# A change to a kernel

A Trainium2 kernel in raw Bass. Each change is traced through the code before it is run; then its result is given, and at the end why.

## The inputs

From the reference program:

~~~python
D_MODEL = 1024
BATCH = 1
SEQ = 1024
DEPTH = 1
DEC_BATCH = 8
DEC_SEQ = 4
PAST_LEN = 4096
PAGE_SIZE = 128
HEAD_DIM = 64
A_HEADS = 4
A_QK = 2 * HEAD_DIM
A_VDIM = 2 * HEAD_DIM
A_WIDTH = A_HEADS * A_VDIM
B_HEADS = 8
B_WIDTH = B_HEADS * HEAD_DIM
MIX_WIDTH = A_WIDTH + B_WIDTH
DILATIONS = ((128, 1), (512, 4), (2048, 16))
B_WINDOW = 2048
COL_SPLITS = (A_HEADS * A_QK, A_HEADS * A_QK, A_WIDTH, B_WIDTH, B_WIDTH, B_WIDTH)
IN_COLS = 2 * A_HEADS * A_QK + A_WIDTH + 3 * B_WIDTH
Q_BLOCK = 128
PEER_HEADS = 8
N_KEYS = 128
N_EXPERTS = N_KEYS * N_KEYS
PEER_TOPK = 16
D_KEY = 128
PEER_BLOCK = 128
RMS_EPS = 1e-6
NEG_INF = -1e30
kernel_name = 'hymba_diffattn_dilated_peer_step'
_drawn_inputs = setup_inputs
def setup_inputs(seed: int = 0) -> dict:
    key = jax.random.key(seed)
    ks = jax.random.split(key, 24)
    f32 = jnp.float32
    n_pages = PAST_LEN // PAGE_SIZE
    n_used = DEC_BATCH * n_pages
    n_phys = n_used + max(1, n_used // 4)
    buf = min(B_WINDOW, PAST_LEN)
    def nrm(k, shape, scale):
        return jax.random.normal(k, shape, f32) * scale
    def gain(k, n):
        return 1.0 + nrm(k, (DEPTH, n), 0.05)
    page_table = jax.random.permutation(ks[4], n_phys)[:n_used].reshape(DEC_BATCH, n_pages).astype(jnp.int32)
    return {
        'x_prompt': nrm(ks[0], (BATCH, SEQ, D_MODEL), 1.0),
        'x_sample': nrm(ks[1], (DEC_BATCH, DEC_SEQ, D_MODEL), 1.0),
        'cache_a_k': nrm(ks[2], (DEPTH, n_phys, PAGE_SIZE, A_HEADS, A_QK), 1.0),
        'cache_a_v': nrm(ks[3], (DEPTH, n_phys, PAGE_SIZE, A_HEADS, A_VDIM), 1.0),
        'page_table': page_table,
        'state_b_k': nrm(ks[5], (DEPTH, DEC_BATCH, buf, B_HEADS, HEAD_DIM), 1.0),
        'state_b_v': nrm(ks[6], (DEPTH, DEC_BATCH, buf, B_HEADS, HEAD_DIM), 1.0),
        'norm1_g': gain(ks[7], D_MODEL),
        'w_in': nrm(ks[8], (DEPTH, D_MODEL, IN_COLS), D_MODEL ** -0.5),
        'qnorm_a': gain(ks[9], HEAD_DIM),
        'knorm_a': gain(ks[10], HEAD_DIM),
        'lambda_q1': nrm(ks[11], (DEPTH, HEAD_DIM), 0.1),
        'lambda_k1': nrm(ks[12], (DEPTH, HEAD_DIM), 0.1),
        'lambda_q2': nrm(ks[13], (DEPTH, HEAD_DIM), 0.1),
        'lambda_k2': nrm(ks[14], (DEPTH, HEAD_DIM), 0.1),
        'subln_g': gain(ks[15], A_VDIM),
        'qnorm_b': gain(ks[16], HEAD_DIM),
        'knorm_b': gain(ks[17], HEAD_DIM),
        'w_out': nrm(ks[18], (DEPTH, MIX_WIDTH, D_MODEL), MIX_WIDTH ** -0.5),
        'norm2_g': gain(ks[19], D_MODEL),
        'peer_wq': nrm(ks[20], (DEPTH, D_MODEL, PEER_HEADS * D_KEY), D_MODEL ** -0.5),
        'peer_subkeys': nrm(ks[21], (DEPTH, PEER_HEADS, 2, N_KEYS, D_KEY // 2), (D_KEY // 2) ** -0.5),
        'peer_u': nrm(ks[22], (DEPTH, N_EXPERTS, D_MODEL), D_MODEL ** -0.5),
        'peer_v': nrm(ks[23], (DEPTH, N_EXPERTS, D_MODEL), 0.25),
    }
def setup_inputs(seed=0):
    import zlib
    import numpy as np
    out = dict(_drawn_inputs(seed))
    spreads = {}
    factors = {'qnorm_b': 4.096}
    for name, (base, spread) in spreads.items():
        noise = np.random.default_rng([zlib.crc32(name.encode()), seed]).standard_normal(out[name].shape)
        drawn = base * np.exp(spread * noise) if base else spread * noise
        out[name] = __import__('jax').numpy.asarray(drawn.astype(out[name].dtype))
    for name, factor in factors.items():
        out[name] = (out[name] * factor).astype(out[name].dtype)
    return out
~~~

## The kernel

This version passes the check below. Parts that the changes do not touch are left out, as marked.

~~~python
from contextlib import ExitStack
import numpy as np
import concourse.bass as bass
from concourse import mybir
F32 = mybir.dt.float32
F32R = mybir.dt.float32r
BF16 = mybir.dt.bfloat16
I32 = mybir.dt.int32
U32 = mybir.dt.uint32
ALU = mybir.AluOpType
ACT = mybir.ActivationFunctionType
AX_X = mybir.AxisListType.X
P = 128
D = 1024
KD = D // P
SEQ = 1024
DB, DQ = 8, 4
NS = DB * DQ
NT = SEQ + NS
TILES = -(-NT // P)
TP = TILES * P
COLS = 3072
SEG = 512
NSEG = COLS // SEG
HD = 64
EPS = 1e-6
NEG = -1e30
# ... lines 28 to 33 stand in the diff
    if not isinstance(value, int) or value > 0:
        eng.wait_ge(sem, value)
def turns(eng, n, body):
    body(0)
    if n > 1:
        with eng.Fori(1, n) as i:
            body(i)
# ... lines 41 to 59 left out
def project(nc, io, sems, ident, bank):
    with ExitStack() as ctx:
        def sb(name, shape, dt=F32):
            return ctx.enter_context(nc.sbuf_tensor(name, shape, dt))
        KH = KD // 2
        w_raw = sb("w_raw", [P, 2, KH, SEG])
        w = [[sb(f"w_{part}{r}", [P, 2, KH, SEG], F32R) for part in ("hi", "lo")] for r in range(2)]
        xn = sb("xn_T", [P, KD, TP])
        x = [[sb(f"x_{part}{r}", [P, KD, P], F32R) for part in ("hi", "lo")] for r in range(3)]
# ... lines 69 to 74 left out
        qkT = [sb(f"qk_T{r}", [P, 4, P]) for r in range(3)]
# ... lines 76 to 87 left out
        x_loaded = [sems(f"x_loaded{r}") for r in range(2)]
# ... lines 89 to 91 left out
        x_hi, x_lo = sems("x_hi_ready"), sems("x_lo_ready")
# ... lines 93 to 99 left out
        QK, K, V = (0, 1, 3, 4), (1, 4), (2, 5)
# ... lines 101 to 113 left out
        def tiles(eng, c, body, between=lambda half: None):
# ... lines 115 to 149 left out
                def store(m, slot):
                    r = ds(tile(m, slot) * P, P)
                    if c in V:
                        sp.wait_ge(h_ready, step(c, m, slot) + 1)
                        sp.dma_start(io["va" if c == 2 else "vb"][r, :], h[slot][:, :]).then_inc(h_stored[slot], 16)
                    else:
                        sp.wait_ge(qkT_ready, nth(c, m, slot) + 1)
                        if c in K:
                            sp.dma_start(io["ka" if c == 1 else "kb"][r, :], hn[slot][:, :]).then_inc(hn_stored[slot], 16)
                        at = 4 * QK.index(c)
                        sp.dma_start(io["qkT"][at:at + 4, :, r].rearrange("b p t -> p b t"), qkT[slot][:, :, :]).then_inc(qkT_stored[slot], 16)
# ... lines 161 to 181 left out
            def products(c, m, slot):
                pe.wait_ge(x_lo, step(c, m, slot) + 1)
                since(pe, h_ready, step(c, m, slot) - 1)
                for k in range(KD):
                    if k % KH == 0:
                        pe.wait_ge(w_lo, 2 * c + k // KH + 1)
                    for a, b in ((0, 0), (0, 1), (1, 0)):
                        ins = nc.tensor.matmul(bank[:, slot, :], x[slot][a][:, k, :], w[c % 2][b][:, k // KH, k % KH, :],
                                               start=(k == 0 and a == b), stop=(k == KD - 1 and a == 1))
                ins.then_inc(made, 1)
# ... lines 192 to 201 left out
                def body(m, slot):
                    products(c, m, slot)
                    t = to_prepare(c, m, slot, 2)
                    if t is not None:
                        transpose_x(t)
                    last = before(c, m, slot)
                    if last and last[0] in QK:
                        transpose_qk(*last)
# ... lines 210 to 260 left out
                def body(m, slot):
                    split_x(c, m, slot)
                    last = before(c, m, slot)
                    if last and last[0] in QK:
                        norm_qk(*last)
                    t = to_prepare(c, m, slot, 1)
                    if t is not None:
                        gain_xT(t)
                    t = to_prepare(c, m, slot, 2)
                    if t is not None:
                        scale_x(t, t % 2)
# ... lines 272 to 326 left out
QT = SEQ // P
NB = 2
def lambda_column(nc, io, sems, out):
    with ExitStack() as ctx:
        def sb(name, shape):
            return ctx.enter_context(nc.sbuf_tensor(name, shape, F32))
        lams = sb("lams", [P, 2, 2, HD])
        prod = sb("lam_prod", [P, 2, HD])
        dots = sb("lam_dots", [P, 2])
# ... lines 336 to 361 left out
def attend_prompt(nc, io, sems, ident, bank, neg_lam, mixer):
    a = mixer == "a"
    with ExitStack() as ctx:
        def sb(name, shape, dt=F32):
            return ctx.enter_context(nc.sbuf_tensor(f"{name}_{mixer}", shape, dt))
        def sem(name):
            return sems(f"{name}_{mixer}")
        MW = 1 if a else 2
# ... lines 370 to 382 left out
        gate = sb("gate", [P, 2 * NB * QT])
        loaded = [sem(f"pr_loaded{u}") for u in range(NB)]
# ... lines 385 to 388 left out
        step = sem("pr_step")
        w_ready = sem("w_ready")
        wT_in_psum = sem("wT_in_psum")
        wT_ready = sem("wT_ready")
# ... lines 393 to 398 stand in the diff
        TURN_GROUPS = NB * MW * sum(GROUPS)
        first_q, first_k = (0, 4) if a else (8, 12)
        v_rows = io["va"] if a else io["vb"]
# ... lines 402 to 405 left out
        def _(sp):
            sp.wait_ge(zeroed, 2 * NB)
            def load(turn, u):
                qt = io["qkT"][ds(turn * NB + (first_q + u), 1), :, 0:SEQ]
                for m in range(2):
                    half = slice(m * HD, (m + 1) * HD)
# ... lines 412 to 418 left out
            def store(turn, n):
                u, i = n // QT, n % QT
                sp.wait_ge(o_ready, turn * TURN_TILES + (n + 1))
                sp.dma_start(io["mix"][i * P:(i + 1) * P, ds(turn * (NB * P) + ((0 if a else SEG) + u * P), P)],
                             o[:, n % 2, :]).then_inc(o_stored[n % 2], 16)
            def turn_of(turn):
                for n in range(TURN_TILES):
                    store(turn, n)
                    if n % QT == QT - 1:
                        load(turn + 1, n // QT)
# ... lines 429 to 436 left out
        def _(pool):
# ... lines 438 to 443 stand in the diff
                u, i = n // QT, n % QT
                for m in range(2):
                    since(pe, s_biased, turn * (2 * TURN_TILES) + max(0, 2 * n + m - 1))
                    for c in range(0, (i + 1) * P, 512):
                        width = min(512, (i + 1) * P - c)
# ... lines 449 to 466 left out
            def weigh_values(turn, n):
                u, i = n // QT, n % QT
                since(pe, o_ready, turn * TURN_TILES + max(0, n - 1))
                width = P // MW
# ... lines 471 to 568 left out
            def turn_of(turn):
                exps(turn, 0)
                for n in range(TURN_TILES):
                    take_weights_T(turn, n)
                    if n + 1 < TURN_TILES:
                        exps(turn, n + 1)
            turns(act, TURNS, turn_of)
PR = P // 4
def attend_sample(nc, io, sems, ident, bank, neg_lam, mixer):
    a = mixer == "a"
    with ExitStack() as ctx:
        def sb(name, shape, dt=F32):
            return ctx.enter_context(nc.sbuf_tensor(f"{name}_s{mixer}", shape, dt))
        def sem(name):
            return sems(f"{name}_s{mixer}")
        TILES_OF = [4] * (PAGES // 4) if a else [2, 2, 2, 1]
# ... lines 585 to 590 left out
        width = SEG // heads
# ... lines 592 to 611 left out
        coef = sb("coef", [P, 1])
# ... lines 613 to 615 left out
        gate = sb("gate", [P, C + 1])
# ... lines 617 to 684 left out
            def store(b):
                pool.wait_ge(o_ready, b + 1)
                pool.dma_start(io["mix"][ds(b * DQ + SEQ, DQ), (0 if a else SEG):(SEG if a else D)], o[:, :]).then_inc(o_stored, 16)
# ... lines 688 to 759 left out
            def turn_of(b):
                for c in range(C):
                    scores(b + 1, c)
                    if c == LAG - 1:
                        transpose_exps(b)
                    if c >= LAG:
                        values(b, c - LAG)
                for c in range(C - LAG, C):
                    values(b, c)
                fold(b)
# ... lines 770 to 823 left out
            def turn_of(b):
                scale_output(b)
                blocks(b + 1)
                for c in range(C + 1):
                    bias_scores(b + 1, c)
                take_output(b)
# ... lines 830 to 850 left out
            def turn_of(b):
                take_exps_T(b)
                exps(b + 1)
            turns(act, DB - 1, turn_of)
            take_exps_T(DB - 1)
PH = 8
TOPK = 16
PICKS = PH * TOPK
def mix_and_route(nc, io, sems, ident, bank):
    with ExitStack() as ctx:
        def sb(name, shape, dt=F32):
            return ctx.enter_context(nc.sbuf_tensor(name, shape, dt))
# ... lines 863 to 865 left out
        iota = sb("iota_sb", [P, P])
# ... lines 867 to 879 left out
        hT = sb("h_T", [P, KD, P])
        xr = sb("h_scaled", [P, D])
        x2T = sb("x2_T", [P, KD, P])
# ... lines 883 to 886 left out
        at = sb("best_at", [P, 2 * PH, TOPK], U32)
# ... lines 888 to 898 left out
        picks = sb("picks", [P, 3, PH, TOPK])
        picksT = sb("picks_T", [P, 3, TP])
        gate = sb("gate4", [P, 24])
# ... lines 902 to 905 left out
        x_loaded = sems("x4_loaded")
# ... lines 907 to 935 left out
        picks_ready = sems("picks_ready")
# ... lines 937 to 942 stand in the diff
            sp.dma_start(g2T[:, :], io["g2"]).then_inc(consts_loaded, 16)
            sp.dma_start(subln[:, :], io["subln"]).then_inc(consts_loaded, 16)
            sp.wait_ge(zeroed, 1)
            for c in range(2):
                half = slice(c * HD, (c + 1) * HD)
# ... lines 948 to 953 left out
            def turn_of(t):
                sp.wait_ge(mT_in_psum, t * 2 + 2)
                sp.dma_start(m_rows[:, :], io["mix"][ds(t * P + P, P), :]).then_inc(m_loaded, 16)
                sp.wait_ge(h_ready, t + 1)
                sp.wait_ge(hT_ready, t * 2 + 2)
                sp.wait_ge(x2T_ready, t * 2 + 2)
# ... lines 960 to 966 stand in the diff
            sp.wait_ge(x2T_stored, 16 * TILES)
            sp.dma_start(io["hT"][:, :, (TILES - 1) * P:TP].rearrange("k p t -> p k t"), hT[:, :, :]).then_inc(hT_stored, 16)
            for n, cols in ((TILES - 1, slice(0, TP - P)), (TILES, slice(TP - P, TP))):
                sp.wait_ge(picksT_ready, n)
# ... lines 971 to 976 stand in the diff
# ... lines 977 to 1033 left out
        def _(act):
# ... lines 1035 to 1042 left out
            def front(t):
                for b in range(2):
                    act.wait_ge(mT_in_psum, t * 2 + b + 1)
                    dst = mT[:, 4 * b:4 * b + 4, :].rearrange("p k t -> p (k t)")
                    if b == 0:
                        nc.scalar.activation(dst, bank[:, b, :], ACT.Copy, scale=subln[:, 0:1]).then_inc(mT_ready, 1)
                    else:
                        nc.scalar.copy(dst, bank[:, b, :]).then_inc(mT_ready, 1)
                act.wait_ge(h_ready, t + 1)
                nc.scalar.activation(sq[:, :], h[:, :], ACT.Square, accum_out=hss[:, :]).then_inc(hss_ready, 1)
                act.wait_ge(hss_ready, t + 1)
# ... lines 1054 to 1059 stand in the diff
                    act.wait_ge(hT_in_psum, t * 2 + b + 1)
                    nc.scalar.copy(hT[:, 4 * b:4 * b + 4, :].rearrange("p k t -> p (k t)"), bank[:, b, :]).then_inc(hT_ready, 1)
# ... lines 1062 to 1090 left out
            def turn_of(t):
                front(t + 1)
                selection(t)
# ... lines 1094 to 1107 left out
        def _(dve):
            S_STEPS = 18
            def norm_mixed(t):
# ... lines 1111 to 1113 left out
                m4 = m_rows[:, 0:SEG].rearrange("p (h e) -> p h e", h=4)
                nc.vector.tensor_tensor(m4, m4, orstd[:, :].unsqueeze(2).broadcast_to([P, 4, P]), ALU.mult).then_inc(m_ready, 1)
            def add_residual(t):
# ... lines 1117 to 1122 stand in the diff
                nc.vector.reciprocal(hrstd[:, :], hstd[:, :]).then_inc(hrstd_ready, 1)
            def top16(n, src, rest, vals, idx, s, t, last_read):
# ... lines 1125 to 1127 left out
                for half in range(2):
                    part = slice(8 * half, 8 * half + 8)
# ... lines 1130 to 1145 left out
            def selection(t, s):
# ... lines 1147 to 1166 left out
                dve.wait_ge(s_step, now())
# ... lines 1168 to 1173 stand in the diff
                        onehot[c][:, :, :, :], side_f[:, c, :, :].unsqueeze(3).broadcast_to([P, PH, TOPK, TOPK]),
                        iota[:, 0:TOPK].unsqueeze(1).unsqueeze(1).broadcast_to([P, PH, TOPK, TOPK]),
                        ALU.is_equal).then_inc(place_equal, 1)
# ... lines 1177 to 1200 left out
            def turn_of(t):
                norm_mixed(t + 1)
                parts = iter((None, add_residual, invert_norm))
                for _ in selection(t, Steps()):
                    part = next(parts, None)
                    if part:
                        part(t + 1)
            turns(dve, TILES - 1, turn_of)
            for _ in selection(TILES - 1, Steps()):
                pass
# ... lines 1211 to 1228 stand in the diff
        gated_ready = sems("gated_ready")
# ... lines 1230 to 1340 stand in the diff
        h_loaded = sems("h5_loaded")
# ... lines 1342 to 1344 left out
        gelu_done = sems("gelu_done")
        weighed = sems("weighed")
        coef_hi, coef_lo = sems("coef_hi_ready"), sems("coef_lo_ready")
# ... lines 1348 to 1354 stand in the diff
            a_part(0, 0)
# ... lines 1356 to 1368 left out
        def _(sp):
            def load_gates(n, i):
                full = io["gates"][:, 0:PIECES * P * HALF].rearrange("p (q i t) -> p q (i t)", q=PIECES, i=P)
                sp.dma_start(g[n][:, 0:PIECES * HALF].rearrange("p (q t) -> p q t", q=PIECES),
                             full[:, :, ds(i * HALF, HALF)]).then_inc(g_loaded[n], 16)
                sp.dma_start(g[n][:, PIECES * HALF:], io["gates"][:, ds(i * REST + PIECES * P * HALF, REST)]).then_inc(g_loaded[n], 16)
            sp.dma_start(u_raw[0][:, :], io["u"][0, :, :]).then_inc(u_loaded[0], 16)
# ... lines 1376 to 1382 stand in the diff
                    if isinstance(s, int) and i == P - 1:
# ... lines 1384 to 1388 left out
            def load_v(s, r):
                if isinstance(s, int) and s == SUPER - 1:
                    return
                for j in range(BLK):
                    sp.wait_ge(v_lo, s * BLK + (j + 1))
                    sp.dma_start(v_raw[j][:, :], io["v"][:, ds(s * BLK + (BLK + j), 1), :].rearrange("p a d -> p (a d)")).then_inc(v_loaded[j], 16)
            pipeline(sp, load, load_v)
# ... lines 1396 to 1417 stand in the diff
                for j in range(BLK):
                    pe.wait_ge(u_hi, s * BLK + (j + 1))
                    pe.wait_ge(u_lo, s * BLK + (j + 1))
                    for c in range(TC):
                        n = j * TC + c
# ... lines 1423 to 1429 stand in the diff
            def outputs(s, r):
                pe.wait_ge(coef_lo, s * BLK + BLK)
                pe.wait_ge(v_lo, s * BLK + BLK)
# ... lines 1433 to 1443 left out
        def _(act):
            def split_u(i, j):
                act.wait_ge(u_loaded[j], 8 * i + (16 - 8 * j))
                since(act, a_in_psum, (i - 1) * TC)
                nc.scalar.copy(u[j][0][:, :], u_raw[j][:, :]).then_inc(u_hi, 1)
            def split_v(s):
                for j in range(BLK):
# ... lines 1451 to 1456 stand in the diff
                for j in range(BLK):
                    i = s * BLK + j
                    if not (isinstance(s, int) and i == P - 1):
                        split_u(i + 1, (j + 1) % BLK)
                    since(act, coef_lo, i - 1)
# ... lines 1462 to 1468 stand in the diff
        @block.vector
        def _(dve):
            def rest(out, raw, hi, ready):
# ... lines 1472 to 1475 left out
            def split_v(s):
                for j in range(BLK):
                    dve.wait_ge(v_hi, s * BLK + (j + 1))
                    rest(v[j][1][:, :], v_raw[j][:, :], v[j][0][:, :], v_lo)
# ... lines 1480 to 1485 stand in the diff
                for j in range(BLK):
# ... lines 1487 to 1513 stand in the diff
def build(nc, io, phases=9):
    with ExitStack() as ctx:
        bank = ctx.enter_context(nc.psum_tensor("banks", [P, 8, 512], F32))
# ... lines 1517 to 1520 left out
            def sems(name):
                own.append(nc.alloc_semaphore(name=name))
                return own[-1]
# ... lines 1524 to 1534 left out
            phase(attend_sample, ident, bank, neg_lam, "b")
# ... lines 1536 to 1542 stand in the diff
def slopes(n):
    return 2.0 ** (-8.0 * np.arange(1, n + 1) / n)
# ... lines 1545 to 1547 left out
def shape_constants():
# ... lines 1549 to 1553 left out
    new = np.arange(DQ)
# ... lines 1555 to 1577 left out
def lay_out(inp):
# ... lines 1579 to 1584 left out
    rows = state_rows()
    tiles_b = len(rows) // P
    kb = a["state_b_k"][0][:, rows].reshape(DB, tiles_b, P, 4, P)
    vb = a["state_b_v"][0][:, rows].reshape(DB, tiles_b, P, SEG)
    m = {
# ... lines 1590 to 1596 left out
        "cache_v": a["cache_a_v"][0].reshape(n_phys, P, SEG),
        "page_table": a["page_table"].reshape(1, -1),
        "win_k": c(kb.transpose(0, 4, 1, 3, 2)).reshape(DB, P, tiles_b * SEG),
# ... lines 1600 to 1613 stand in the diff
    nc = bacc.Bacc("TRN2", target_bir_lowering=False, num_devices=1)
    arrays = lay_out(inputs)
    io = {}
    for name, arr in arrays.items():
        io[name] = nc.dram_tensor(f"in_{name}", arr.shape, mybir.dt.from_np(arr.dtype), kind="ExternalInput").ap()
    for name, shape in OUTS.items():
        io[name] = nc.dram_tensor(f"out_{name}", shape, F32, kind="ExternalOutput").ap()
    for name, shape in SCRATCH.items():
        io[name] = nc.dram_tensor(f"scratch_{name}", shape, F32).ap()
# ... lines 1623 to 1629 stand in the diff
    (kbp, _), (vbp, _) = new("kb", HD), new("vb", HD)
    window = (1, DB, STATE, 8, HD)
    return (y[:SEQ].reshape(1, SEQ, D), y[SEQ:].reshape(DB, DQ, D), kap, vap, kas, vas,
            kbp, vbp, o["win_k_out"].reshape(window), o["win_v_out"].reshape(window))
~~~

## The check

Each version is built for the chip and then run in the instruction-level simulator with its race detector on. The run must end, and the outputs must be finite and agree with the reference within bounds. A version can fail by a data race, a semaphore race, a deadlock, NaN or inf, wrong values, a read of memory that it has not written, or a refusal by the build. The simulator fills memory that was never written with NaN and refuses most reads of bytes that still belong to an earlier tile.

## Change 1, to the kernel above

~~~diff
--- before.py
+++ after.py
@@ -28,6 +28,9 @@
 PAST, PAGE, STATE = 4096, 128, 2048
 PAGES = PAST // PAGE
 LAM_INIT = 0.8 - 0.6
+GT = 3
+D0 = GT * P
+ND = NT - D0
 DILATIONS = ((128, 1), (512, 4), (2048, 16))
 ds = bass.ds
 def since(eng, sem, value):
@@ -393,6 +396,7 @@
         o_in_psum = sem("o_in_psum")
         o_ready = sem("o_ready")
         o_stored = [sem(f"o_stored{par}") for par in range(2)]
+        window_moved = sem("window_moved")
         TURNS = UNITS // NB
         TURN_TILES = NB * QT
         GROUPS = [-(-(i + 1) // 4) for i in range(QT)]
@@ -438,6 +442,15 @@
             for u in range(NB):
                 for m in range(2):
                     nc.gpsimd.memset(q[u][(1 - m) * HD:(2 - m) * HD, m, :], 0.0).then_inc(zeroed, 1)
+            state, out, new = ("state_k", "win_k_out", "kb") if a else ("state_v", "win_v_out", "vb")
+            move = (STATE - DQ) * SEG
+            src, dst = (io[x].rearrange("b s c -> b (s c)") for x in (state, out))
+            pool.dma_start(dst[:, move:], io[new][SEQ:NT, :].rearrange("(b q) c -> b (q c)", q=DQ)).then_inc(window_moved, 16)
+            for b in range(DB):
+                pool.wait_ge(window_moved, 16 * (b + 1))
+                pool.dma_start(dst[b, 0:move].rearrange("(a c) -> a c", a=64),
+                               src[b, DQ * SEG:].rearrange("(a c) -> a c", a=64)).then_inc(window_moved, 16)
+            pool.wait_ge(window_moved, 16 * (DB + 1))
         @block.tensor
         def _(pe):
             def scores(turn, n):
@@ -937,6 +950,8 @@
         picks_in_psum = sems("picks_in_psum")
         picksT_ready = sems("picksT_ready")
         picksT_stored = sems("picksT_stored")
+        h_rows_stored, xr_rows_stored = sems("h_rows_stored"), sems("xr_rows_stored")
+        picks_rows_stored = sems("picks_rows_stored")
         block = ctx.enter_context(nc.Block())
         @block.sync
         def _(sp):
@@ -960,7 +975,14 @@
                 sp.dma_start(x_rows[:, :], io["x"][ds(t * P + P, P), :]).then_inc(x_loaded, 16)
                 sp.dma_start(io["hT"][:, :, ds(t * P, P)].rearrange("k p t -> p k t"), hT[:, :, :]).then_inc(hT_stored, 16)
                 sp.dma_start(io["x2T"][:, :, ds(t * P, P)].rearrange("k p t -> p k t"), x2T[:, :, :]).then_inc(x2T_stored, 16)
+                sp.dma_start(io["h_rows"][ds(t * P, P), :], h[:, :]).then_inc(h_rows_stored, 16)
+                sp.dma_start(io["xr_rows"][ds(t * P, P), :], xr[:, :]).then_inc(xr_rows_stored, 16)
+                if not (isinstance(t, int) and t == 0):
+                    sp.wait_ge(picks_ready, t)
+                    sp.dma_start(io["picks_rows"][ds(t * P - P, P), :], picks[:, :, :, :].rearrange("p c h s -> p (c h s)")).then_inc(picks_rows_stored, 16)
             turns(sp, TILES - 1, turn_of)
+            sp.wait_ge(picks_ready, TILES - 1)
+            sp.dma_start(io["picks_rows"][(TILES - 2) * P:(TILES - 1) * P, :], picks[:, :, :, :].rearrange("p c h s -> p (c h s)")).then_inc(picks_rows_stored, 16)
             sp.wait_ge(hT_ready, 2 * TILES)
             sp.wait_ge(x2T_ready, 2 * TILES)
             sp.dma_start(io["x2T"][:, :, (TILES - 1) * P:TP].rearrange("k p t -> p k t"), x2T[:, :, :]).then_inc(x2T_stored, 16)
@@ -971,6 +993,9 @@
                 sp.dma_start(io["picksT"][:, :, cols], picksT[:, :, cols]).then_inc(picksT_stored, 16)
             sp.wait_ge(hT_stored, 16 * TILES)
             sp.wait_ge(picksT_stored, 32)
+            sp.wait_ge(h_rows_stored, 16 * (TILES - 1))
+            sp.wait_ge(xr_rows_stored, 16 * (TILES - 1))
+            sp.wait_ge(picks_rows_stored, 16 * (TILES - 1))
         @block.tensor
         def _(pe):
             def front(t):
@@ -1054,6 +1079,7 @@
                 nc.scalar.activation(hstd[:, :], hss[:, :], ACT.Sqrt, bias=eps[:, :], scale=1.0 / D).then_inc(hstd_ready, 1)
                 act.wait_ge(hrstd_ready, t + 1)
                 since(act, x2T_in_psum, t * 2)
+                since(act, xr_rows_stored, t * 16)
                 nc.scalar.activation(xr[:, :], h[:, :], ACT.Copy, scale=hrstd[:, 0:1]).then_inc(xr_ready, 1)
                 since(act, hT_stored, t * 16)
                 for b in range(2):
@@ -1117,6 +1143,7 @@
                 dve.wait_ge(h_in_psum, t + 1)
                 dve.wait_ge(x_loaded, t * 16 + 16)
                 since(dve, hT_in_psum, t * 2)
+                since(dve, h_rows_stored, t * 16)
                 nc.vector.tensor_tensor(h[:, :], bank[:, 2:4, :].rearrange("p b c -> p (b c)"), x_rows[:, :], ALU.add).then_inc(h_ready, 1)
             def invert_norm(t):
                 dve.wait_ge(hstd_ready, t + 1)
@@ -1168,6 +1195,7 @@
                 nc.vector.tensor_copy(side_f[:, :, :, :].rearrange("p c h s -> p (c h s)"),
                                       side[:, :, :, :].rearrange("p c h s -> p (c h s)")).then_inc(s_step, s.up())
                 since(dve, picks_in_psum, t)
+                since(dve, picks_rows_stored, 0 if isinstance(t, int) and t == 0 else 16 * t)
                 dve.wait_ge(s_step, now())
                 for c in range(2):
                     nc.vector.tensor_tensor(
@@ -1211,18 +1239,18 @@
 E_GROUP = 8
 RING = 4
 HALF = P // 2
-PIECES = NT // HALF
-REST = NT % HALF
+PIECES = ND // HALF
+REST = ND % HALF
 def spread_gates(nc, io, sems, bank, x2):
     with ExitStack() as ctx:
         def sb(name, shape, dt=F32):
             return ctx.enter_context(nc.sbuf_tensor(name, shape, dt))
         iota = sb("iota5", [P, P])
-        picksT = sb("picks_T5", [P, 3, TP])
+        picksT = sb("picks_T5", [P, 3, ND])
         row1 = [sb(f"onehot_i1_{r}", [P, E_GROUP, P]) for r in range(RING)]
         row2 = [sb(f"gated_i2_{r}", [P, E_GROUP, P]) for r in range(RING)]
         stage = [sb(f"stage{r}", [P, P * HALF]) for r in range(2)]
-        gate = sb("gate5", [P, P // E_GROUP])
+        x2_raw = sb("x2_raw", [P, ND])
         picks_loaded = sems("picks_loaded")
         places_ready = sems("places_ready")
         plain_ready = sems("plain_ready")
@@ -1230,111 +1258,108 @@
         rows_used = sems("rows_used")
         staged = sems("staged")
         stored = [sems(f"stage_stored{r}") for r in range(2)]
-        x2_raw = sb("x2_raw", [P, NT])
         x_loaded = sems("x5_loaded")
         x_hi, x_lo = sems("x2_hi_ready"), sems("x2_lo_ready")
+        GROUPS = ND // E_GROUP
         PER_PIECE = HALF // E_GROUP
-        PER_TURN = 2 * PER_PIECE
-        assert PIECES // 2 == KD
+        X_EVERY = GROUPS // KD
+        def split_here(g):
+            return g // X_EVERY if g % X_EVERY == 2 and g // X_EVERY < KD else None
         block = ctx.enter_context(nc.Block())
-        def tiles(eng, body):
-            turns(eng, PIECES // 2, lambda t: body(t, PER_TURN))
-            body(PIECES // 2, REST // E_GROUP)
         @block.sync
         def _(sp):
             sp.dma_start(iota[:, :], io["iota"]).then_inc(picks_loaded, 16)
-            sp.dma_start(picksT[:, :, :], io["picksT"]).then_inc(picks_loaded, 16)
-            sp.dma_start(x2_raw[:, :], io["x2T"][0, :, 0:NT]).then_inc(x_loaded, 16)
-            def load_x(t):
-                sp.wait_ge(x_lo, t + 1)
-                sp.dma_start(x2_raw[:, :], io["x2T"][ds(t + 1, 1), :, 0:NT].rearrange("a p t -> (a p) t")).then_inc(x_loaded, 16)
-            def store(t):
-                for r in range(2):
-                    sp.wait_ge(staged, t * PER_TURN + (r + 1) * PER_PIECE)
-                    sp.dma_start(io["gates"][:, ds(t * (2 * P * HALF) + r * (P * HALF), P * HALF)],
-                                 stage[r][:, :]).then_inc(stored[r], 16)
-            def turn_of(t):
-                load_x(t)
-                store(t)
-            turns(sp, KD - 1, turn_of)
-            store(KD - 1)
-            sp.wait_ge(staged, PIECES * PER_PIECE + REST // E_GROUP)
-            sp.dma_start(io["gates"][:, PIECES * P * HALF:], stage[0][:, 0:P * REST]).then_inc(stored[0], 16)
-            sp.wait_ge(stored[0], 16 * (PIECES // 2 + 1))
-            sp.wait_ge(stored[1], 16 * (PIECES // 2))
+            sp.dma_start(picksT[:, :, :], io["picksT"][:, :, D0:NT]).then_inc(picks_loaded, 16)
+            sp.dma_start(x2_raw[:, :], io["x2T"][0, :, D0:NT]).then_inc(x_loaded, 16)
+            pieces = [(q, HALF) for q in range(PIECES)] + ([(PIECES, REST)] if REST else [])
+            k = 1
+            for q, width in pieces:
+                done = q * PER_PIECE + width // E_GROUP
+                while k < KD and (k - 1) * X_EVERY + 2 < done:
+                    sp.wait_ge(x_lo, k)
+                    sp.dma_start(x2_raw[:, :], io["x2T"][k, :, D0:NT]).then_inc(x_loaded, 16)
+                    k += 1
+                sp.wait_ge(staged, done)
+                sp.dma_start(io["gates"][:, q * P * HALF:q * P * HALF + P * width],
+                             stage[q % 2][:, 0:P * width]).then_inc(stored[q % 2], 16)
+            for r in range(2):
+                sp.wait_ge(stored[r], 16 * len(pieces[r::2]))
         @block.vector
         def _(dve):
             dve.wait_ge(picks_loaded, 32)
-            def one_hots(t, groups):
-                for g in range(groups):
-                    since(dve, rows_used, t * PER_TURN + (g - RING + 1))
-                    toks = ds(t * P + g * E_GROUP, E_GROUP)
-                    nc.vector.memset(gate[:, g:g + 1], 0.0)
-                    if g == 2 and groups == PER_TURN:
-                        dve.wait_ge(x_hi, t + 1)
-                        nc.vector.tensor_tensor(x2[1][:, ds(t, 1), :].rearrange("p a t -> p (a t)"), x2_raw[:, :],
-                                                x2[0][:, ds(t, 1), :].rearrange("p a t -> p (a t)").bitcast(F32),
-                                                ALU.subtract).then_inc(x_lo, 1)
-                    for c, row, ready in ((1, row2, plain_ready), (0, row1, places_ready)):
-                        nc.vector.tensor_tensor(row[g % RING][:, :, :], iota[:, :].unsqueeze(1).broadcast_to([P, E_GROUP, P]),
-                                                picksT[:, c, toks].unsqueeze(2).broadcast_to([P, E_GROUP, P]),
-                                                ALU.is_equal).then_inc(ready, 1)
-            tiles(dve, one_hots)
+            for g in range(GROUPS):
+                since(dve, rows_used, g - RING + 1)
+                toks = slice(g * E_GROUP, (g + 1) * E_GROUP)
+                k = split_here(g)
+                if k is not None:
+                    dve.wait_ge(x_hi, k + 1)
+                    nc.vector.tensor_tensor(x2[1][:, k, :], x2_raw[:, :], x2[0][:, k, :].bitcast(F32),
+                                            ALU.subtract).then_inc(x_lo, 1)
+                for c, row, ready in ((1, row2, plain_ready), (0, row1, places_ready)):
+                    nc.vector.tensor_tensor(row[g % RING][:, :, :], iota[:, :].unsqueeze(1).broadcast_to([P, E_GROUP, P]),
+                                            picksT[:, c, toks].unsqueeze(2).broadcast_to([P, E_GROUP, P]),
+                                            ALU.is_equal).then_inc(ready, 1)
         @block.gpsimd
         def _(pool):
             pool.wait_ge(picks_loaded, 32)
-            def gated(t, groups):
-                for g in range(groups):
-                    pool.wait_ge(plain_ready, t * PER_TURN + (g + 1))
-                    toks = ds(t * P + g * E_GROUP, E_GROUP)
-                    nc.gpsimd.tensor_tensor(row2[g % RING][:, :, :], row2[g % RING][:, :, :],
-                                            picksT[:, 2, toks].unsqueeze(2).broadcast_to([P, E_GROUP, P]),
-                                            ALU.mult).then_inc(gated_ready, 1)
-            tiles(pool, gated)
+            for g in range(GROUPS):
+                pool.wait_ge(plain_ready, g + 1)
+                toks = slice(g * E_GROUP, (g + 1) * E_GROUP)
+                nc.gpsimd.tensor_tensor(row2[g % RING][:, :, :], row2[g % RING][:, :, :],
+                                        picksT[:, 2, toks].unsqueeze(2).broadcast_to([P, E_GROUP, P]),
+                                        ALU.mult).then_inc(gated_ready, 1)
         @block.tensor
         def _(pe):
-            def products(t, groups):
-                for g in range(groups):
-                    pe.wait_ge(places_ready, t * PER_TURN + (g + 1))
-                    pe.wait_ge(gated_ready, t * PER_TURN + (g + 1))
-                    since(pe, staged, t * PER_TURN + max(0, g - 3))
-                    for j in range(E_GROUP):
-                        ins = nc.tensor.matmul(bank[:, 2 * (g % 4) + j // 4, (j % 4) * P:(j % 4 + 1) * P],
-                                               row1[g % RING][:, j, :], row2[g % RING][:, j, :], start=True, stop=True)
-                    ins.then_inc(rows_used, 1)
-            tiles(pe, products)
+            for g in range(GROUPS):
+                pe.wait_ge(places_ready, g + 1)
+                pe.wait_ge(gated_ready, g + 1)
+                since(pe, staged, g - 3)
+                for j in range(E_GROUP):
+                    ins = nc.tensor.matmul(bank[:, 2 * (g % 4) + j // 4, (j % 4) * P:(j % 4 + 1) * P],
+                                           row1[g % RING][:, j, :], row2[g % RING][:, j, :], start=True, stop=True)
+                ins.then_inc(rows_used, 1)
         @block.scalar
         def _(act):
-            def take_products(t, groups):
-                if groups == PER_TURN:
-                    act.wait_ge(x_loaded, t * 16 + 16)
-                    nc.scalar.copy(x2[0][:, ds(t, 1), :].rearrange("p a t -> p (a t)"), x2_raw[:, :]).then_inc(x_hi, 1)
-                width = HALF if groups == PER_TURN else REST
-                for g in range(groups):
-                    r, at = g // PER_PIECE, g % PER_PIECE * E_GROUP
-                    act.wait_ge(rows_used, t * PER_TURN + (g + 1))
-                    if at == 0:
-                        since(act, stored[r], t * 16)
-                    src = bank[:, 2 * (g % 4):2 * (g % 4) + 2, :].rearrange("p b (t i) -> p i (b t)", i=P)
-                    dst = stage[r][:, 0:P * width].rearrange("p (i t) -> p i t", i=P)
-                    nc.scalar.copy(dst[:, :, at:at + E_GROUP], src).then_inc(staged, 1)
-            tiles(act, take_products)
+            for g in range(GROUPS):
+                k = split_here(g)
+                if k is not None:
+                    act.wait_ge(x_loaded, k * 16 + 16)
+                    nc.scalar.copy(x2[0][:, k, :], x2_raw[:, :]).then_inc(x_hi, 1)
+                q, at = g // PER_PIECE, g % PER_PIECE * E_GROUP
+                width = HALF if q < PIECES else REST
+                act.wait_ge(rows_used, g + 1)
+                if at == 0:
+                    since(act, stored[q % 2], 16 * (q // 2))
+                src = bank[:, 2 * (g % 4):2 * (g % 4) + 2, :].rearrange("p b (t i) -> p i (b t)", i=P)
+                dst = stage[q % 2][:, 0:P * width].rearrange("p (i t) -> p i t", i=P)
+                nc.scalar.copy(dst[:, :, at:at + E_GROUP], src).then_inc(staged, 1)
 BLK = 2
 SUPER = P // BLK
-TC = 3
-CH = NT // TC
+TC = 2
+CH = ND // TC
 def run_experts(nc, io, sems, bank, x2):
     with ExitStack() as ctx:
         def sb(name, shape, dt=F32):
             return ctx.enter_context(nc.sbuf_tensor(name, shape, dt))
-        yT = sb("y_T", [P, KD, NT])
+        yT = sb("y_T", [P, KD, ND])
         u_raw = [sb(f"u_raw{j}", [P, KD * P]) for j in range(BLK)]
         u = [[sb(f"u_{part}{j}", [P, KD * P], F32R) for part in ("hi", "lo")] for j in range(BLK)]
         v_raw = [sb(f"v_raw{j}", [P, D]) for j in range(BLK)]
         v = [[sb(f"v_{part}{j}", [P, D], F32R) for part in ("hi", "lo")] for j in range(BLK)]
-        g = [sb(f"gates{j}", [P, NT]) for j in range(BLK)]
-        w = [sb(f"gelu{j}", [P, NT]) for j in range(BLK)]
-        coef = [[[sb(f"coef_{part}{r}{j}", [P, NT], F32R) for part in ("hi", "lo")] for j in range(BLK)] for r in range(2)]
+        g = [sb(f"gates{j}", [P, ND]) for j in range(BLK)]
+        w = [sb(f"gelu{j}", [P, ND]) for j in range(BLK)]
+        coef = [[[sb(f"coef_{part}{r}{j}", [P, ND], F32R) for part in ("hi", "lo")] for j in range(BLK)] for r in range(2)]
+        PK = P // SUPER
+        UNITS_S = PK * GT
+        picks = sb("picks_tok", [P, GT, 3, P])
+        expert = sb("expert_tok", [P, GT, P], U32)
+        x_tok = sb("x_tok", [P, GT, D])
+        y_tok = sb("y_tok", [P, GT, D])
+        u_tok = [sb(f"u_tok{r}", [P, D]) for r in range(GT)]
+        v_tok = [sb(f"v_tok{r}", [P, D]) for r in range(GT)]
+        dots = [sb(f"dots{r}", [P, PK, GT]) for r in range(2)]
+        share = sb("share", [P, PK, GT])
+        gate = sb("gate6", [P, 1 + UNITS_S])
         u_loaded = [sems(f"u_loaded{j}") for j in range(BLK)]
         g_loaded = [sems(f"g_loaded{j}") for j in range(BLK)]
         v_loaded = [sems(f"v_loaded{j}") for j in range(BLK)]
@@ -1348,7 +1373,15 @@
         y_in_psum = sems("y_in_psum")
         y_added = sems("y_added")
         y_stored = sems("y_stored")
-        window_moved = sems("window_moved")
+        tok_loaded = sems("tok_loaded")
+        tok_step = sems("tok_step")
+        experts_ready = sems("experts_ready")
+        u_tok_loaded = [sems(f"u_tok_loaded{r}") for r in range(GT)]
+        v_tok_loaded = [sems(f"v_tok_loaded{r}") for r in range(GT)]
+        dotted = sems("dotted")
+        dots_gelu = sems("dots_gelu")
+        share_ready = sems("share_ready")
+        v_tok_added = sems("v_tok_added")
         AN, YN = BLK * TC, KD * TC
         block = ctx.enter_context(nc.Block())
         def pipeline(eng, a_part, y_part):
@@ -1376,7 +1409,7 @@
             sp.dma_start(v_raw[0][:, :], io["v"][:, 0, :]).then_inc(v_loaded[0], 16)
             sp.dma_start(v_raw[1][:, :], io["v"][:, 1, :]).then_inc(v_loaded[1], 16)
             load_gates(0, 0)
-            sp.dma_start(yT[:, :, :], io["hT"][:, :, 0:NT].rearrange("k p t -> p k t")).then_inc(h_loaded, 16)
+            sp.dma_start(yT[:, :, :], io["hT"][:, :, D0:NT].rearrange("k p t -> p k t")).then_inc(h_loaded, 16)
             def load(s, r):
                 for j in range(BLK):
                     i, n = s * BLK + j, (j + 1) % BLK
@@ -1396,22 +1429,32 @@
             for k in range(KD):
                 sp.wait_ge(y_added, SUPER * YN - (KD - 1 - k) * TC)
                 sp.dma_start(io["yT"][k, :, :], yT[:, k, :]).then_inc(y_stored, 16)
-            sp.wait_ge(y_stored, 16 * KD)
+            sp.wait_ge(v_tok_added, SUPER * UNITS_S)
+            sp.dma_start(io["y_rows"].rearrange("(n p) d -> p n d", p=P), y_tok[:, :, :]).then_inc(y_stored, 16)
+            sp.wait_ge(y_stored, 16 * (KD + 1))
         @block.gpsimd
         def _(pool):
-            move = (STATE - DQ) * SEG
-            pool.wait_ge(h_loaded, 16)
-            n = 0
-            for state, out, new in (("state_k", "win_k_out", "kb"), ("state_v", "win_v_out", "vb")):
-                src, dst = (io[x].rearrange("b s c -> b (s c)") for x in (state, out))
-                pool.dma_start(dst[:, move:], io[new][SEQ:NT, :].rearrange("(b q) c -> b (q c)", q=DQ)).then_inc(window_moved, 16)
-                for b in range(DB):
-                    n += 1
-                    pool.wait_ge(window_moved, 16 * n)
-                    pool.dma_start(dst[b, 0:move].rearrange("(a c) -> a c", a=64),
-                                   src[b, DQ * SEG:].rearrange("(a c) -> a c", a=64)).then_inc(window_moved, 16)
-                n += 1
-                pool.wait_ge(window_moved, 16 * n)
+            rows = slice(0, D0)
+            pool.dma_start(picks[:, :, :, :].rearrange("p n c k -> p n (c k)"),
+                           io["picks_rows"][rows, :].rearrange("(n p) c -> p n c", p=P)).then_inc(tok_loaded, 16)
+            pool.dma_start(u_tok[0][:, :], io["g2_row"].partition_broadcast(P).rearrange("p a d -> p (a d)")).then_inc(tok_loaded, 16)
+            pool.dma_start(x_tok[:, :, :], io["xr_rows"][rows, :].rearrange("(n p) d -> p n d", p=P)).then_inc(tok_loaded, 16)
+            pool.dma_start(y_tok[:, :, :], io["h_rows"][rows, :].rearrange("(n p) d -> p n d", p=P)).then_inc(tok_loaded, 16)
+            def fetch(table, buf, n, loaded):
+                k, tile = n // GT, n % GT
+                pool.indirect_dma_start(
+                    out=buf[tile][:, :], out_offset=None, in_=io[table],
+                    in_offset=bass.IndirectOffsetOnAxis(ap=expert[:, tile, k:k + 1], axis=0)).then_inc(loaded[tile], 16)
+            pool.wait_ge(experts_ready, 1)
+            for n in range(P * GT):
+                since(pool, dotted, n - GT + 1)
+                fetch("u_rows", u_tok, n, u_tok_loaded)
+                if n >= UNITS_S:
+                    since(pool, v_tok_added, n - UNITS_S - GT + 1)
+                    fetch("v_rows", v_tok, n - UNITS_S, v_tok_loaded)
+            for n in range(P * GT - UNITS_S, P * GT):
+                since(pool, v_tok_added, n - GT + 1)
+                fetch("v_rows", v_tok, n, v_tok_loaded)
         @block.tensor
         def _(pe):
             def activations(s, r):
@@ -1423,7 +1466,7 @@
                         since(pe, gelu_done, s * AN + (n - 3))
                         for k in range(KD):
                             for a, b in ((0, 0), (0, 1), (1, 0)):
-                                ins = nc.tensor.matmul(bank[:, (AN * r + n) % 4, 0:CH], u[j][a][:, k * P:(k + 1) * P],
+                                ins = nc.tensor.matmul(bank[:, n % 4, 0:CH], u[j][a][:, k * P:(k + 1) * P],
                                                        x2[b][:, k, c * CH:(c + 1) * CH], start=(k == 0 and a == b),
                                                        stop=(k == KD - 1 and a == 1))
                         ins.then_inc(a_in_psum, 1)
@@ -1451,6 +1494,9 @@
                     act.wait_ge(v_loaded[j], s * 16 + 16)
                     since(act, y_in_psum, s * YN)
                     nc.scalar.copy(v[j][0][:, :], v_raw[j][:, :]).then_inc(v_hi, 1)
+            def gelu_dots(s, r):
+                act.wait_ge(dotted, s * UNITS_S + UNITS_S)
+                nc.scalar.activation(dots[r][:, :, :], dots[r][:, :, :], ACT.Gelu).then_inc(dots_gelu, 1)
             def gelus(s, r):
                 if not (isinstance(s, int) and s == 0):
                     split_v(s - 1)
@@ -1462,7 +1508,11 @@
                     for c in range(TC):
                         n = j * TC + c
                         act.wait_ge(a_in_psum, s * AN + (n + 1))
-                        nc.scalar.activation(w[j][:, c * CH:(c + 1) * CH], bank[:, (AN * r + n) % 4, 0:CH], ACT.Gelu).then_inc(gelu_done, 1)
+                        nc.scalar.activation(w[j][:, c * CH:(c + 1) * CH], bank[:, n % 4, 0:CH], ACT.Gelu).then_inc(gelu_done, 1)
+                    act.wait_ge(weighed, i + 1)
+                    since(act, y_in_psum, s * YN - YN)
+                    nc.scalar.copy(coef[r][j][0][:, :], w[j][:, :]).then_inc(coef_hi, 1)
+                gelu_dots(s, r)
             split_u(0, 0)
             pipeline(act, gelus, lambda s, r: None)
             split_v(SUPER - 1)
@@ -1480,6 +1530,26 @@
             def coef_rest(i, r, j):
                 dve.wait_ge(coef_hi, i + 1)
                 rest(coef[r][j][1][:, :], w[j][:, :], coef[r][j][0][:, :], coef_lo)
+            def dot(s, r, n):
+                k, tile = n // GT, n % GT
+                dve.wait_ge(u_tok_loaded[tile], s * (16 * PK) + 16 * (k + 1))
+                since(dve, dots_gelu, s - 1)
+                nc.vector.memset(gate[:, 1 + n:2 + n], 0.0)
+                nc.vector.tensor_tensor_reduce(u_tok[tile][:, :], u_tok[tile][:, :], x_tok[:, tile, :], 1.0, 0.0, ALU.mult, ALU.add,
+                                               dots[r][:, k, tile:tile + 1]).then_inc(dotted, 1)
+            def shares(s, r):
+                dve.wait_ge(dots_gelu, s + 1)
+                since(dve, v_tok_added, s * UNITS_S)
+                nc.vector.tensor_tensor(share[:, :, :], dots[r][:, :, :],
+                                        picks[:, :, 2, ds(s * PK, PK)].rearrange("p n k -> p k n"), ALU.mult).then_inc(share_ready, 1)
+                dve.wait_ge(share_ready, s + 1)
+            def add_tok(s, n):
+                k, tile = n // GT, n % GT
+                dve.wait_ge(v_tok_loaded[tile], s * (16 * PK) + 16 * (k + 1))
+                since(dve, v_tok_added, s * UNITS_S + (n - GT + 1))
+                out = y_tok[:, tile, :]
+                nc.vector.scalar_tensor_tensor(out, v_tok[tile][:, :], share[:, k, tile:tile + 1], out,
+                                               ALU.mult, ALU.add).then_inc(v_tok_added, 1)
             def weigh(s, r):
                 if not (isinstance(s, int) and s == 0):
                     split_v(s - 1)
@@ -1487,27 +1557,41 @@
                     i = s * BLK + j
                     if not (isinstance(s, int) and i == P - 1):
                         split_u(i + 1, (j + 1) % BLK)
+                    for n in range(j * UNITS_S // BLK, (j + 1) * UNITS_S // BLK):
+                        dot(s, r, n)
                     dve.wait_ge(gelu_done, s * AN + (j + 1) * TC)
                     dve.wait_ge(g_loaded[j], s * 32 + 32)
                     nc.vector.tensor_tensor(w[j][:, :], w[j][:, :], g[j][:, :], ALU.mult).then_inc(weighed, 1)
-                    dve.wait_ge(weighed, i + 1)
-                    since(dve, y_in_psum, s * YN - YN)
-                    nc.vector.tensor_copy(coef[r][j][0][:, :], w[j][:, :]).then_inc(coef_hi, 1)
-                    if j < BLK - 1 or (isinstance(s, int) and s == 0):
-                        coef_rest(i, r, j)
+                    if j:
+                        coef_rest(i - 1, r, j - 1)
+                if isinstance(s, int) and s == 0:
+                    coef_rest(BLK - 1, r, BLK - 1)
             def add(s, r):
+                last = isinstance(s, int) and s == SUPER - 1
                 since(dve, y_added, s * YN)
+                shares(s, r)
+                done = 0
                 for n in range(YN):
                     k, c = n // TC, n % TC
                     dve.wait_ge(y_in_psum, s * YN + (n + 1))
                     out = yT[:, k, c * CH:(c + 1) * CH]
                     nc.vector.tensor_tensor(out, out, bank[:, 4 + n % 4, 0:CH], ALU.add).then_inc(y_added, 1)
-                    if n == 2 and not (isinstance(s, int) and s == SUPER - 1):
+                    if n == 2 and not last:
                         coef_rest(s * BLK + (2 * BLK - 1), 1 - r, BLK - 1)
+                    while done < UNITS_S * (n + 1) // YN:
+                        add_tok(s, done)
+                        done += 1
             def add_last(s, r):
                 if isinstance(s, int) and s == SUPER - 1:
                     split_v(s)
                 add(s, r)
+            dve.wait_ge(tok_loaded, 64)
+            nc.vector.scalar_tensor_tensor(expert[:, :, :], picks[:, :, 0, :], float(P), picks[:, :, 1, :],
+                                           ALU.mult, ALU.add).then_inc(tok_step, 1)
+            for tile in range(GT):
+                nc.vector.tensor_tensor(x_tok[:, tile, :], x_tok[:, tile, :], u_tok[0][:, :], ALU.mult).then_inc(tok_step, 1)
+            dve.wait_ge(tok_step, 1 + GT)
+            nc.vector.memset(gate[:, 0:1], 0.0).then_inc(experts_ready, 1)
             split_u(0, 0)
             dve.wait_ge(h_loaded, 16)
             pipeline(dve, weigh, add_last)
@@ -1536,7 +1620,7 @@
         if phases >= 4:
             phase(mix_and_route, ident, bank)
             with ExitStack() as later:
-                x2 = [later.enter_context(nc.sbuf_tensor(f"x2_{part}", [P, KD, NT], F32R)) for part in ("hi", "lo")]
+                x2 = [later.enter_context(nc.sbuf_tensor(f"x2_{part}", [P, KD, ND], F32R)) for part in ("hi", "lo")]
                 phase(spread_gates, bank, x2)
                 if phases >= 5:
                     phase(run_experts, bank, x2)
@@ -1600,14 +1684,15 @@
         "win_v": c(vb.transpose(0, 2, 1, 3)).reshape(DB, P, tiles_b * SEG),
         "state_k": a["state_b_k"].reshape(DB, STATE, SEG), "state_v": a["state_b_v"].reshape(DB, STATE, SEG),
         "sub_keys": c(a["peer_subkeys"][0].transpose(1, 3, 0, 2)).reshape(P, 8, P),
+        "u_rows": a["peer_u"][0], "v_rows": a["peer_v"][0], "g2_row": a["norm2_g"],
         "u": c(a["peer_u"][0].reshape(P, P, KD, P).transpose(1, 3, 2, 0)).reshape(P, P, KD * P),
         "v": a["peer_v"][0].reshape(P, P, D),
     }
     m.update(shape_constants())
     return m
 OUTS = {"ka": (TP, SEG), "va": (TP, SEG), "kb": (TP, SEG), "vb": (TP, SEG),
-        "win_k_out": (DB, STATE, SEG), "win_v_out": (DB, STATE, SEG), "yT": (KD, P, NT)}
-SCRATCH = {"qkT": (16, P, TP), "mix": (TP, D), "picksT": (P, 3, TP), "gates": (P, P * NT), "hT": (KD, P, TP), "x2T": (KD, P, TP)}
+        "win_k_out": (DB, STATE, SEG), "win_v_out": (DB, STATE, SEG), "yT": (KD, P, ND), "y_rows": (D0, D)}
+SCRATCH = {"qkT": (16, P, TP), "mix": (TP, D), "picksT": (P, 3, TP), "gates": (P, P * ND), "h_rows": (TP, D), "xr_rows": (TP, D), "picks_rows": (TP, 3 * P), "hT": (KD, P, TP), "x2T": (KD, P, TP)}
 def kernel(**inputs):
     import concourse.bacc as bacc
     from concourse.bass_utils import run_bass_kernel_spmd as run
@@ -1623,7 +1708,7 @@
     build(nc, io)
     got = run(nc, [{f"in_{k}": v for k, v in arrays.items()}], core_ids=[0]).results[0]
     o = {name: np.asarray(got[f"out_{name}"]) for name in OUTS}
-    y = o["yT"].reshape(D, NT).T
+    y = np.concatenate([o["y_rows"], o["yT"].reshape(D, ND).T])
     new = lambda name, width: (o[name][:SEQ].reshape(1, 1, SEQ, -1, width),
                                o[name][SEQ:NT].reshape(1, DB, DQ, -1, width))
     (kap, kas), (vap, vas) = new("ka", P), new("va", P)
~~~

### Trace

1. The diff, in order.
 - Constants: GT=3, D0=384, ND=672.
 - `attend_prompt`: the window copies move here from `run_experts`, still on the gpsimd queue, with semaphore `window_moved`.
 - `mix_and_route`: three row stores (`h_rows`, `xr_rows`, `picks_rows`) and their semaphores, with guards on ACT (`xr`) and DVE (`h`, `picks`).
 - `spread_gates`: works on columns D0:NT, loops unrolled, `gate` removed, PIECES=10, REST=32.
 - `run_experts`: TC=2, CH=336. New `picks_tok`, `expert_tok`, `x_tok`, `y_tok`, `u_tok`, `v_tok`, `dots`, `share`, `gate6`; gathers on Pool, dots and adds on DVE, `gelu_dots` and the `coef_hi` copy on ACT.
 - `x2` shrinks to ND. Inputs, outputs, scratch and final assembly are extended.

2. Window copies. `kb` and `vb` are written by `project`, an earlier phase; `window_moved` counts 16 per DMA and each later DMA waits for the earlier ones: 16, then 16*(b+1), finally 16*9=144. Destinations `move:` and `0:move` are disjoint. The queue waits before the block ends. Nothing here is open.

3. Row stores in `mix_and_route`. Could DVE overwrite `h` under the store? SP turn t stores tile t after `h_ready` t+1, and `add_residual(t+1)` waits `since(dve, h_rows_stored, t * 16)` with t+1, so 16*(t+1): that store is included. `xr` is stored after `x2T_ready` 2t+2, which depends on the transposes of `xr`, and ACT guards with the same count.
 For `picks`, SP turn t stores tile t-1 after `picks_ready` t; DVE selection(t) waits 16*t. At t=8 it waits 128: the loop stores tiles 0..6 and the tail stores tile 7, eight in all. Could SP turn t be blocked by selection(t)? Its printed waits need the front of tile t and selection(t-1) only. The cycle does not form in the printed lines. The lines where `picks_ready` is incremented are left out.

4. `spread_gates`. GROUPS=84, X_EVERY=10, so splits occur at g=2, 12, ..., 72. SP piece 0: done=8, 2<8, waits `x_lo` 1 and loads k=1, which ACT needs at g=12. Piece 7: done=64, 62<64 loads k=7, needed at g=72. Stage 0's last piece q=10 waits 16*5, and pieces 0,2,4,6,8 give five stores; final counts are 6 and 5 stores. ACT at g=12 waits `x_loaded` 32 after finishing g=11; DVE at g=12 waits `x_hi` 2; PE trails both. The counts agree.

5. Space in `run_experts`, bytes per partition: yT 21504, u_raw and v_raw 16384, u and v 32768, g and w 10752, coef 21504, picks 4608, expert 1536, four token buffers of 12288 each 49152, x2 43008. The sum is 201216, against about 212992 usable on the Trainium skill's SBUF page. The margin is over 11 KiB before small tensors, so this closes.

6. Token setup. `tok_loaded` 64 covers four DMAs. `expert` is picks0*128+picks1, matching `peer_u` reshaped (i1, i2). `u_tok[0]` holds the gain until `tok_step` reaches 4 and `experts_ready` fires; only then do gathers overwrite it. The values are sound.

7. Gather flow on Pool. PK=128//64=2, UNITS_S=6. For each n the queue runs `since(pool, dotted, n - GT + 1)`, u fetch n, then for n>=6 `since(pool, v_tok_added, n - UNITS_S - GT + 1)` and v fetch n-6.
 - n=0..2: no wait. n=5: dotted 3.
 - n=6: dotted 4, u6, then v0 (value -2, no wait).
 - n=8: dotted 6, u8, then v2 (value 0, no wait).
 - n=9: dotted 7, u9, then a wait for `v_tok_added` >= 1 before v3.
 - u10 is issued only after that wait, u11 only after `v_tok_added` >= 2.
 Question: does DVE produce the first `v_tok_added` before it needs u10?

8. DVE order. weigh(0) runs dots 0..5. weigh(1) runs global dots 6..8 in j=0 and 9..11 in j=1. Dot 10 is `dot(1, r, 4)`: k=1, tile=1, waiting `u_tok_loaded[1]` >= 1*32+32=64, that is the fourth load on tile 1: u1, u4, u7, u10. So weigh(1) cannot pass dot 10 without u10.
 `v_tok_added` is incremented only in `add_tok`, inside `add`. In add(0), `while done < UNITS_S * (n + 1) // YN` with YN=16 first holds at n=2 (18//16=1). So the first increment needs add(0) to have passed n=2.

9. The interior of `pipeline` is left out past `a_part(0, 0)`; is weigh(1) before add(0)? add(0) at n=0 waits `y_in_psum` 1. PE `outputs(0)` first waits `v_lo` 2, and DVE raises `v_lo` in `split_v(0)`, called by weigh(1) (`split_v(s - 1)`); `add_last` calls `split_v` only at s == 63. Also add(0) at n=2 runs `coef_rest(3, ...)`, which waits `coef_hi` 4; ACT raises that after `weighed` 4, from weigh(1), before the n=2 `add_tok`. So the printed lines alone fix that the first `add_tok` follows all of weigh(1)'s weighing, hence dot 10. The opposite order would hang as well.

10. The cycle, with real values: DVE sits in weigh(1) at `u_tok_loaded[1]` >= 64 with 48 there; `dotted` is 10. Pool sits at `v_tok_added` >= 1 with 0 there, holding u10 behind it in its queue. `since` skips only ints not above zero; value 1 is a real wait. Nothing else increments either semaphore. ACT stops at `gelu_dots(1)` (`dotted` 12) or at `weighed` 4, and PE at coefficients, so neither can help. The lag of six units is one super-step, while the DVE runs dots a full super-step ahead of adds, and the three v buffers absorb only v0..v2.

11. Other places, briefly. `bank[:, n % 4]` has AN=4, so `(AN*r+n)%4` equals n%4. `dots[r]` reuse waits `dots_gelu` s-1, and ACT's copy into `coef` waits `y_in_psum` for the previous use. `share` is rewritten after `v_tok_added` s*6. No earlier failure appears.

12. Forecast: the earlier phases run, then `run_experts` stops in its second super-step on every schedule, Pool and DVE waiting on each other. A race is only a remote possibility beside this certain hang.

Verdict before the run: it deadlocks (chance of passing: 3 in 100).

### Result

The version deadlocked.

~~~text
DeadlockException: Deadlock detected!
simulate(): machine quiescent with 48 timeline(s) still parked — deadlock:
  core 0 I-14177: parked on SemWait { wait: SyncWait { sync_type: semaphore, id: 131, ant_name: Some("v_tok_added"), wait_mode: sem_ge_imm, wait_value: Some(1), wait_reg: None }, receive_overhead_ns: 8 }
  core 0 I-17428: parked on SemWait { wait: SyncWait { sync_type: semaphore, id: 117, ant_name: Some("y_added"), wait_mode: sem_ge_imm, wait_value: Some(1), wait_reg: None }, receive_overhead_ns: 29 }
~~~

## Trying a fix

Steps 7 to 10 found it: the parked `v_tok_added` >= 1 is Pool's wait before v3, ahead of u10. The `y_added` >= 1 wait is likely PE's, in left-out `outputs` lines. The v lag must be eight or nine; six is the fault, eight the smallest cure.

~~~diff
--- before.py
+++ after.py
@@ -1447,11 +1447,12 @@
                     in_offset=bass.IndirectOffsetOnAxis(ap=expert[:, tile, k:k + 1], axis=0)).then_inc(loaded[tile], 16)
             pool.wait_ge(experts_ready, 1)
+            V_LAG = UNITS_S + GT - 1
             for n in range(P * GT):
                 since(pool, dotted, n - GT + 1)
                 fetch("u_rows", u_tok, n, u_tok_loaded)
-                if n >= UNITS_S:
-                    since(pool, v_tok_added, n - UNITS_S - GT + 1)
-                    fetch("v_rows", v_tok, n - UNITS_S, v_tok_loaded)
-            for n in range(P * GT - UNITS_S, P * GT):
+                if n >= V_LAG:
+                    since(pool, v_tok_added, n - V_LAG - GT + 1)
+                    fetch("v_rows", v_tok, n - V_LAG, v_tok_loaded)
+            for n in range(P * GT - V_LAG, P * GT):
                 since(pool, v_tok_added, n - GT + 1)
                 fetch("v_rows", v_tok, n, v_tok_loaded)
~~~

With lag eight, v3 follows u11, so DVE can finish weigh(1) and reach add(0). In the other direction v5 follows u13, before u15 waits for dot 12, which comes after add(0). Both offsets repeat every six units, and the tail issues the last eight v gathers. Buffers and guards stay the same. The remaining risk is a fault the hang hid, such as a race or wrong values in the token path; that seems less likely than a pass. Chance of passing: 80 in 100.

The patched version passed the check.

The run confirms the cure: lag eight removes the cycle, and no hidden second fault appeared in the simulator (the patched version was not run on a chip). No added wait, and each v fetch keeps its guard value; what is given up is two units of v lookahead. "eight or nine" holds for this one-for-one loop; nine was not run. Naming PE for `y_added` guesses at left-out lines.

## Why change 1 failed

An in-order queue must not put a wait for a step ahead of a fetch which that step needs, directly or through the steps that must run before it. The rule comes from the code, from its queue order and its waits. Before the change Pool only moved the windows here, so no gather stood behind a wait on DVE. The Trainium skill's hang page lists unsatisfiable semaphore waits as a cause of hangs, so a chip would hang too (not run).

The trace in hindsight. The forecast was right, by the real cause. Steps 7 to 10 decided it, and the message names the very wait they found.

One side remark in step 10 is false: "PE at coefficients". `coef_lo` 2 is reached in weigh(0), which runs both `coef_rest` calls for s=0, and `v_lo` 2 in weigh(1), before dot 10. The message's `y_added` >= 1 shows an engine, likely PE, past that point.

Step 9 could not see the left-out body of `pipeline` but fixed the order from printed waits, and the result bears it out. The store and spread counts in steps 3 and 4 hold: the hang in `run_experts` means that the run got past those phases, and the patched version passed with them unchanged.

To carry over. When one queue interleaves prefetches for two consumers with different lags, write its issue order beside the consumer's order and find the first wait that sits ahead of a fetch the consumer needs before it can satisfy that wait.
